# A change to a kernel

A Trainium2 kernel in Tile. Each change is traced through the code before it is run; then its result is given, and at the end why.

## The inputs

From the reference program:

~~~python
D_MODEL = 1024
BATCH = 1
SEQ = 1024
DEPTH = 1
DEC_BATCH = 8
DEC_SEQ = 1
PAST_LEN = 8192
PAGE_SIZE = 128
GLA_HEADS = 4
GLA_DK = D_MODEL // 2 // GLA_HEADS
GLA_DV = D_MODEL // GLA_HEADS
GLA_KEY_WIDTH = GLA_HEADS * GLA_DK
GLA_VAL_WIDTH = GLA_HEADS * GLA_DV
GATE_RANK = 16
GATE_TAU = 16.0
CHUNK = 64
POOL_WINDOWS = (2, 4, 8, 16)
POOL_GROUPS = 4
POOL_WIDTH = D_MODEL
POOL_GROUP_DIM = POOL_WIDTH // POOL_GROUPS
POOL_HIST = max(POOL_WINDOWS) - 1
N_MEM = 256
XA_HEADS = 4
XA_HEAD_DIM = D_MODEL // XA_HEADS
XA_WIDTH = XA_HEADS * XA_HEAD_DIM
N_BRANCH = 3
BRANCH_WIDTH = D_MODEL
EPS = 1e-6
SPLITS = (GLA_KEY_WIDTH, GLA_KEY_WIDTH, GLA_VAL_WIDTH, GLA_VAL_WIDTH, GATE_RANK,
          POOL_WIDTH, POOL_WIDTH, XA_WIDTH, XA_WIDTH, N_BRANCH * D_MODEL)
N_IN = sum(SPLITS)
kernel_name = 'gla_pool_xattn_hybrid_step'
_drawn_inputs = setup_inputs
def setup_inputs(seed: int = 0) -> dict:
    key = jax.random.key(seed)
    ks = jax.random.split(key, 24)
    f32 = jnp.float32
    nrm = lambda kk, shape, scale: jax.random.normal(kk, shape, f32) * scale
    return {
        'x_prompt': nrm(ks[0], (BATCH, SEQ, D_MODEL), 1.0),
        'x_sample': nrm(ks[1], (DEC_BATCH, DEC_SEQ, D_MODEL), 1.0),
        'mem_prompt': nrm(ks[2], (BATCH, N_MEM, D_MODEL), 1.0),
        'cache_mem_k': nrm(ks[3], (DEPTH, DEC_BATCH, N_MEM, XA_HEADS, XA_HEAD_DIM), 1.0),
        'cache_mem_v': nrm(ks[4], (DEPTH, DEC_BATCH, N_MEM, XA_HEADS, XA_HEAD_DIM), 1.0),
        'state_gla': nrm(ks[5], (DEPTH, DEC_BATCH, GLA_HEADS, GLA_DK, GLA_DV), 1.0),
        'state_pool': nrm(ks[6], (DEPTH, DEC_BATCH, POOL_HIST, POOL_WIDTH), 1.0),
        'w_in': nrm(ks[7], (DEPTH, D_MODEL, N_IN), D_MODEL ** -0.5),
        'w_a2': nrm(ks[8], (DEPTH, GATE_RANK, GLA_KEY_WIDTH), GATE_RANK ** -0.5),
        'b_a': nrm(ks[9], (DEPTH, GLA_KEY_WIDTH), 0.1),
        'gla_gain': 1.0 + nrm(ks[10], (DEPTH, GLA_VAL_WIDTH), 0.1),
        'pool_w': nrm(ks[11], (DEPTH, POOL_GROUPS, POOL_GROUP_DIM, POOL_GROUP_DIM), POOL_GROUP_DIM ** -0.5),
        'pool_scale': 1.0 + nrm(ks[12], (DEPTH, POOL_WIDTH), 0.1),
        'w_mk': nrm(ks[13], (DEPTH, D_MODEL, XA_WIDTH), D_MODEL ** -0.5),
        'w_mv': nrm(ks[14], (DEPTH, D_MODEL, XA_WIDTH), D_MODEL ** -0.5),
        'w_branch': nrm(ks[15], (DEPTH, N_BRANCH, BRANCH_WIDTH, D_MODEL), BRANCH_WIDTH ** -0.5),
        'w_out': nrm(ks[16], (DEPTH, D_MODEL, D_MODEL), D_MODEL ** -0.5),
        'norm_gain': 1.0 + nrm(ks[17], (DEPTH, D_MODEL), 0.1),
        'final_gain': 1.0 + nrm(ks[18], (D_MODEL,), 0.1),
    }
def setup_inputs(seed=0):
    import zlib
    import numpy as np
    out = dict(_drawn_inputs(seed))
    spreads = {}
    factors = {}
    for name, (base, spread) in spreads.items():
        noise = np.random.default_rng([zlib.crc32(name.encode()), seed]).standard_normal(out[name].shape)
        drawn = base * np.exp(spread * noise) if base else spread * noise
        out[name] = __import__('jax').numpy.asarray(drawn.astype(out[name].dtype))
    for name, factor in factors.items():
        out[name] = (out[name] * factor).astype(out[name].dtype)
    return out
~~~

## The kernel

This version passes the check below. Parts that the changes do not touch are left out, as marked.

~~~python
import math
from contextlib import ExitStack
import concourse.bass as bass
import concourse.tile as tile
from concourse import mybir
from concourse.masks import make_identity
from concourse._compat import with_exitstack
F32 = mybir.dt.float32
F32R = mybir.dt.float32r
I32 = mybir.dt.int32
U8 = mybir.dt.uint8
BF16 = mybir.dt.bfloat16
AF = mybir.ActivationFunctionType
ALU = mybir.AluOpType
AX = mybir.AxisListType
P = 128
D = 1024
T = 1024
NS = 8
TT = T + NS
NK = D // P
NH = 4
DK = 128
DV = 256
NM = 256
EPS = 1e-6
TAU = 16.0
CH = ((0, 384), (384, 384), (768, 264))
WINDOWS = (2, 4, 8, 16)
HIST = 15
O_Q, O_K, O_V, O_G, O_A, O_U, O_PG, O_XQ, O_XG, O_M = (
    0, 512, 1024, 2048, 3072, 3088, 4112, 5136, 6160, 7184)
EW = 1032
EXP_LN_SET = 6
SILU_C = 'reciprocal'
SILU_A = 'reciprocal'
SILU_B = 'table'
NE = 35
@with_exitstack
def trunk_kernel(ctx: ExitStack, tc: tile.TileContext,
                 x_p, x_s, mem, ck, cv, st_gla, st_pool, w_in, w_a2, b_a, gla_gain,
                 pool_w, pool_scale, w_mk, w_mv, w_branch, w_out, norm_gain, final_gain,
                 y_p, y_s, o_mk, o_mv, o_gla_p, o_pool_p, o_gla_s, o_pool_s):
    nc = tc.nc
    x_p, x_s, mem = x_p[0], x_s[:, 0, :], mem[0]
    ck, cv, st_gla, st_pool = ck[0], cv[0], st_gla[0], st_pool[0]
    w_in, w_a2, b_a, gla_gain = w_in[0], w_a2[0], b_a[0], gla_gain[0]
    pool_w, pool_scale, w_mk, w_mv = pool_w[0], pool_scale[0], w_mk[0], w_mv[0]
# ... lines 49 to 53 left out
    table = {"load": None, "others": []}
    def exp_ln_table():
        load = nc.scalar.add_instruction(mybir.InstLoadActFuncSet(
            act_func_set_id=EXP_LN_SET, name=nc.get_next_instruction_name(), engine=nc.scalar.engine,
            ins=[], outs=[]))
        for i in table["others"]:
            tc.add_manual_dep(load.ins, i.ins.name, nosync, reason="table set")
        table["load"], table["others"] = load, []
    def act(out, x, func, **kw):
        i = nc.scalar.activation(out, x, func, **kw)
        if func in (AF.Sigmoid, AF.Silu):
            table["others"].append(i)
        else:
            tc.add_manual_dep(i.ins, table["load"].ins.name, nosync, reason="table set")
    exp_ln_table()
    last = {}
    lo_eng = [nc.vector]
    cp = ctx.enter_context(tc.tile_pool(name="cp", bufs=1))
    ep = ctx.enter_context(tc.tile_pool(name="ep", bufs=NE))
    wp = ctx.enter_context(tc.tile_pool(name="wp", bufs=2))
    sp = ctx.enter_context(tc.tile_pool(name="sp", bufs=3))
    tp = ctx.enter_context(tc.tile_pool(name="tp", bufs=4))
    ps = ctx.enter_context(tc.tile_pool(name="ps", bufs=1, space=bass.MemoryType.PSUM))
    dr = ctx.enter_context(tc.tile_pool(name="dr", bufs=1, space=bass.MemoryType.DRAM))
    def PS():
        return ps.tile([P, 512], F32, tag="pp", name="pp", bufs=4)
    def PC():
        return ps.tile([P, 512], F32, tag="pc", name="pc", bufs=3)
    def PQ():
        return ps.tile([P, 512], F32, tag="pq", name="pq", bufs=1)
    def shaped(t, shape):
        n = math.prod(shape)
        t = t[:, :n]
        if len(shape) == 2:
            t = t.rearrange("p (a b) -> p a b", a=shape[0])
        elif len(shape) == 3:
            t = t.rearrange("p (a b c) -> p a b c", a=shape[0], b=shape[1])
        return t
    def E(shape, dt=F32, name="e"):
        return shaped(ep.tile([P, EW], dt, tag="e", name=name), shape)
    def KV(shape, name="kv"):
        return shaped(ep.tile([P, EW], F32, tag="kv", name=name, bufs=4), shape)
    def S(w=384, name="s"):
        return sp.tile([P, 384], F32, tag="s", name=name, bufs=3)[:, :w]
    def N(name="n"):
        return sp.tile([P, 256], F32, tag="n", name=name, bufs=2)
    def tiny(w, name="t"):
        return tp.tile([P, 16], F32, tag="t", name=name, bufs=3)[:, :w]
    def tiny2(w, name="t2"):
        return tp.tile([P, 16], F32, tag="t2", name=name, bufs=3)[:, :w]
    ident = cp.tile([P, P], F32, name="ident")
    make_identity(nc, ident)
    amask = cp.tile([P, P], U8, name="amask")
# ... lines 107 to 111 left out
    smask = cp.tile([P, 384], BF16, name="smask")
    nc.gpsimd.memset(smask, 1.0)
    nc.gpsimd.memset(smask.rearrange("p (c t) -> p c t", t=64)[:, :, 0:1], 0.0)
    epst = cp.tile([P, 4], F32, name="epst")
    nc.gpsimd.memset(epst[:, 1:2], 1.0)
    nc.gpsimd.memset(epst[:, 2:3], -0.5 * math.log(DK))
    one_c, lnq_c = epst[:, 1:2], epst[:, 2:3]
    vec = cp.tile([P, 32], F32, name="vec")
# ... lines 120 to 125 left out
    rc = cp.tile([P, 4, 16], F32, name="rc")
# ... lines 127 to 133 left out
    sel = cp.tile([P, 4, NS], F32, name="sel")
# ... lines 135 to 141 left out
    for i in range(2):
        a = cp.tile([P, P], F32, name=f"att{i}")
        nc.gpsimd.memset(a, 0.0)
        atts.append(a)
    pm = cp.tile([P, 2, NS, 32], F32, name="pm")
# ... lines 147 to 149 left out
    xq_scr = [dr.tile([NS, 256], F32, name=f"xqs{h}") for h in range(NH)]
    v_scr = [dr.tile([NS, 256], F32, name=f"vs{h}") for h in range(NH)]
    acc_scr = [[dr.tile([P, TT], F32, name=f"acc{n}_{d}") for d in range(NK)] for n in range(2)]
    def after(later, earlier):
        tc.add_manual_dep(later.ins, earlier.ins.name, nosync, reason="issue order")
    def split(dst_hi, dst_lo, src, eng=nc.vector):
        last["split"] = nc.scalar.activation(dst_hi, src, AF.Copy)
        eng.tensor_tensor(dst_lo, src, dst_hi.bitcast(F32), op=ALU.subtract)
    def split_new(t, w, name):
        hi, lo = E([w], F32R, name=name + "h"), E([w], F32R, name=name + "l")
        split(hi, lo, t)
        return hi, lo
    def load_raw(src, kb, n, alloc=None):
        raw = alloc([kb, n]) if alloc else shaped(wp.tile([P, 1024], F32, tag="wr", name="wr"), [kb, n])
        nc.sync.dma_start(out=raw, in_=src.rearrange("(k p) n -> p k n", p=P))
        return raw
    def load_w(src, kb, n, raw=None):
        if raw is None:
            raw = load_raw(src, kb, n)
        hi, lo = (shaped(wp.tile([P, 1024], F32R, tag=g, name=g), [kb, n]) for g in ("wh", "wl"))
        split(hi, lo, raw, lo_eng[0])
        return hi, lo
    def mm3(out, lh, ll, rh, rl, start, stop):
        nc.tensor.matmul(out, lhsT=lh, rhs=rh, start=start, stop=False)
        nc.tensor.matmul(out, lhsT=lh, rhs=rl, start=False, stop=False)
        nc.tensor.matmul(out, lhsT=ll, rhs=rh, start=False, stop=stop)
    def projT_k(w, rhs, evac):
        hi, lo = w
        ts = [PS() for _ in CH]
        for k in range(NK):
            for t, (c0, cw) in zip(ts, CH):
                mm3(t[:, :cw], hi[:, k, :], lo[:, k, :], rhs[k][0][:, c0:c0 + cw], rhs[k][1][:, c0:c0 + cw],
                    k == 0, k == NK - 1)
        for t, (c0, cw) in zip(ts, CH):
            evac(t[:, :cw], c0, cw)
    def projT(w, rhs, evac):
        for _ in chunks_of(w, rhs, evac):
            pass
    def chunks_of(w, rhs, evac):
        hi, lo = w
        for c0, cw in CH:
            t = PS()
            for k in range(NK):
                mm3(t[:, :cw], hi[:, k, :], lo[:, k, :], rhs[k][0][:, c0:c0 + cw], rhs[k][1][:, c0:c0 + cw],
                    k == 0, k == NK - 1)
            evac(t[:, :cw], c0, cw)
            yield
    def w_of(off):
        return load_w(w_in[:, off:off + P], NK, P)
    def proj_silu(off, dst, how):
        for _ in silu_chunks(off, dst, how):
            pass
    def silu_chunks(off, dst, how):
        def evac(t, c0, cw):
            d = dst[:, c0:c0 + cw]
            if how == "table":
                act(d, t, AF.Silu)
                return
            e = S(cw, "es")
            act(e, t, AF.Exp, scale=-1.0)
            if how == "reciprocal":
                nc.vector.tensor_scalar(e, e, 1.0, None, op0=ALU.add)
                nc.vector.reciprocal(e, e)
            else:
                act(e, e, AF.Ln, bias=one_c)
                act(e, e, AF.Exp, scale=-1.0)
            last["silu"] = nc.vector.tensor_tensor(d, t, e, op=ALU.mult)
        yield from chunks_of(w_of(off), hT, evac)
    def rstd_of(ssq, inv_n, parts=P, tiny=tiny):
        n = ssq.shape[-1]
        v = tiny(n, "rv")[:parts]
        r = tiny(n, "rr")[:parts]
        q = tiny(n, "rq")[:parts]
        nc.vector.tensor_scalar(v, ssq, inv_n, EPS, op0=ALU.mult, op1=ALU.add)
        act(r, v, AF.Ln)
        act(r, r, AF.Exp, scale=-0.5)
        nc.vector.tensor_tensor(q, r, r, op=ALU.mult)
        nc.vector.tensor_tensor(q, q, v, op=ALU.mult)
        nc.vector.tensor_scalar(q, q, -0.5, 1.5, op0=ALU.mult, op1=ALU.add)
        nc.vector.tensor_tensor(r, r, q, op=ALU.mult)
        return r
# ... lines 231 to 233 left out
    def mem_w(h):
        return [(w[i * 512:(i + 1) * 512, h * DV:(h + 1) * DV], 4, DV) for w in (w_mk, w_mv) for i in range(2)]
    raw0 = [load_raw(*a, alloc=KV) for a in mem_w(0)]
    x_t = []
    for tb in range(8):
        x = E([D], name=f"x{tb}")
        nc.sync.dma_start(out=x, in_=x_p[tb * P:(tb + 1) * P, :])
        x_t.append(x)
    xs_t = E([D], name="xs")[:NS]
    nc.sync.dma_start(out=xs_t, in_=x_s)
    memT = [E([2, 2, NM], F32R, name=f"memT{i}") for i in range(4)]
    for k2 in range(NK // 2):
        t = PC()
        for j in range(2):
            for a in range(2):
                k = 2 * k2 + j
                nc.tensor.transpose(t[:, j * NM + a * P: j * NM + (a + 1) * P], memx[a][:, k * P:(k + 1) * P], ident)
        tv = t.rearrange("p (j m) -> p j m", j=2)
        split(memT[k2][:, :, 0, :], memT[k2][:, :, 1, :], tv)
    last["mem"] = last["split"]
    mkv = []
    def mem_proj(h):
        mkv.append(E([2, 2, DV], name=f"mkv{h}"))
        for o, dst in ((0, o_mk), (1, o_mv)):
            ws = [load_w(*mem_w(h)[2 * o + i], raw=raw0[2 * o + i] if h == 0 else None) for i in range(2)]
            ts = [PS() for a in range(2)]
            for k in range(NK):
                hi, lo = ws[k // 4]
                m = memT[k // 2][:, k % 2]
                for a in range(2):
                    mm3(ts[a][:, :DV], m[:, 0, a * P:(a + 1) * P], m[:, 1, a * P:(a + 1) * P],
                        hi[:, k % 4, :], lo[:, k % 4, :], k == 0, k == NK - 1)
            for a in range(2):
                nc.scalar.activation(mkv[h][:, o, a, :], ts[a][:, :DV], AF.Copy)
            nc.gpsimd.dma_start(out=dst.rearrange("(a p) n -> p a n", p=P)[:, :, h * DV:(h + 1) * DV],
                                in_=mkv[h][:, o])
    hT = [(E([TT], F32R, name=f"hTh{k}"), E([TT], F32R, name=f"hTl{k}")) for k in range(NK)]
    ssq = cp.tile([P, 16], F32, name="ssq")
    nc.vector.memset(ssq, 1.0)
    def hT_of(k, sl, tv):
        hi, lo = hT[k][0][:, sl], hT[k][1][:, sl]
        last["norm"] = nc.scalar.activation(hi, tv, AF.Copy, scale=ngain[:, k:k + 1])
        nc.vector.scalar_tensor_tensor(lo, tv, ngain[:, k:k + 1], hi.bitcast(F32), op0=ALU.mult, op1=ALU.subtract)
    def norm_half(i):
        xt = x_t[4 * i:4 * i + 4]
        for j in range(4):
            jk = KV([D], name="junk")
            sq = nc.scalar.activation(jk, xt[j], AF.Square, accum_out=ssq[:, 4 * i + j:4 * i + j + 1])
            after(sq, last["norm" if i else "mem"])
        r = rstd_of(ssq[:, 4 * i:4 * i + 4], 1.0 / D)
        for j in range(4):
            nc.vector.tensor_scalar(xt[j], xt[j], r[:, j:j + 1], None, op0=ALU.mult)
        for k in range(NK):
            t = PC()
            for j in range(4):
                nc.tensor.transpose(t[:, j * P:(j + 1) * P], xt[j][:, k * P:(k + 1) * P], ident)
            hT_of(k, slice(512 * i, 512 * i + 512), t)
    def norm_sample():
        jk = KV([D], name="junk")
        after(nc.scalar.activation(jk[:NS], xs_t, AF.Square, accum_out=ssq[:NS, 8:9]), last["norm"])
        r = rstd_of(ssq[:NS, 8:9], 1.0 / D, NS)
        nc.vector.tensor_scalar(xs_t, xs_t, r, None, op0=ALU.mult)
        t = PQ()
        for k in range(NK):
            nc.tensor.transpose(t[:, k * NS:(k + 1) * NS], xs_t[:, k * P:(k + 1) * P], ident[:NS, :NS])
        for k in range(NK):
            hT_of(k, slice(T, TT), t[:, k * NS:(k + 1) * NS])
    def perm(ap):
        return ap.rearrange("p (j r) -> p r j", j=4)[:, 0:2, :]
    def perm8(ap):
        return ap.rearrange("p (i j) -> p i j", i=2)
    queries = {}
    def cross_q(h, i):
        if i == 0:
            queries[h] = [], tp.tile([P, 2, NS], F32, tag="xqs", name="xqs", bufs=2)
        xq, xqs = queries[h]
        xq.append([E([TT], F32R, name=f"xq{i}{j}") for j in range(2)])
        def evac(t, c0, cw):
            hi, lo = (x[:, c0:c0 + cw] for x in xq[i])
            nc.scalar.activation(hi, t, AF.Copy, scale=1.0 / 16.0)
            nc.vector.scalar_tensor_tensor(lo, t, 1.0 / 16.0, hi.bitcast(F32), op0=ALU.mult, op1=ALU.subtract)
            if c0 + cw > T:
                nc.scalar.activation(xqs[:, i], t[:, T - c0:], AF.Copy, scale=1.0 / 16.0)
        yield from chunks_of(w_of(O_XQ + h * DV + i * P), hT, evac)
    memory = {}
    def cross_memory(h):
        mk, mv = mkv[h][:, 0], mkv[h][:, 1]
        t = PC()
        for i in range(2):
            for a in range(2):
                nc.tensor.transpose(t[:, i * NM + a * P:i * NM + (a + 1) * P], mk[:, a, i * P:(i + 1) * P], ident)
        mkT = [cp.tile([P, 2, NM], F32R, tag="cw", name=f"mkT{j}", bufs=2) for j in range(2)]
        split(mkT[0], mkT[1], t.rearrange("p (i m) -> p i m", i=2))
        mvs = [m.rearrange("p (a n) -> p a n", a=2) for m in split_new(mv.rearrange("p a n -> p (a n)"), 2 * DV, "mvs")]
        memory[h] = mkT, mvs
    def cross_head(h, br):
        if h == 0:
            cross_memory(0)
            for i in range(2):
                for _ in cross_q(0, i):
                    pass
        xq, xqs = queries[h]
        mkT, mvs = memory[h]
        t = PQ()
        for i in range(2):
            nc.tensor.transpose(t[:NS, i * P:(i + 1) * P], xqs[:, i], ident)
        qn = N("qn")
        nc.vector.tensor_copy(qn[:NS], t[:NS, :DV])
        nc.gpsimd.dma_start(out=xq_scr[h], in_=qn[:NS])
        pT, sc_t = [], {}
        def scores(t2):
            t = sc_t[t2] = PC()
            for j in range(2):
                for i in range(2):
                    cs = slice((2 * t2 + j) * P, (2 * t2 + j + 1) * P)
                    mm3(t[:, j * NM:(j + 1) * NM], xq[i][0][:, cs], xq[i][1][:, cs], mkT[0][:, i], mkT[1][:, i],
                        i == 0, i == 1)
            nm = tiny(2, "nm")
            nc.vector.tensor_reduce(nm, t.rearrange("p (j m) -> p j m", j=2), axis=AX.X, op=ALU.max, negate=True)
            p = sp.tile([P, 2, NM], F32, tag="p", name="p", bufs=2)
            sm = tiny(2, "sm")
            for j in range(2):
                act(p[:, j], t[:, j * NM:(j + 1) * NM], AF.Exp, bias=nm[:, j:j + 1], accum_out=sm[:, j:j + 1])
            nc.vector.reciprocal(sm, sm)
            for j in range(2):
                nc.vector.tensor_scalar(p[:, j], p[:, j], sm[:, j:j + 1], None, op0=ALU.mult)
            sc_t[t2] = p
        def weights_t(t2):
            p = sc_t[t2]
            t = PC()
            for a in range(2):
                for j in range(2):
                    nc.tensor.transpose(t[:, (2 * a + j) * P:(2 * a + j + 1) * P], p[:, j, a * P:(a + 1) * P], ident)
            if t2 % 2 == 0:
                pT.append([E([2, 512], F32R, name=f"pT{j}") for j in range(2)])
            hi, lo = (x[:, :, 256 * (t2 % 2):256 * (t2 % 2) + 256] for x in pT[t2 // 2])
            split(hi, lo, t.rearrange("p (a t) -> p a t", a=2))
        def values(hf, i):
            t = PC()
            cs = slice(i * P, (i + 1) * P)
            for a in range(2):
                mm3(t, mvs[0][:, a, cs], mvs[1][:, a, cs], pT[hf][0][:, a], pT[hf][1][:, a], a == 0, a == 1)
            bs = br[i][:, 512 * hf:512 * hf + 512]
            nc.vector.tensor_tensor(bs, t, bs, op=ALU.mult)
        steps = [lambda: scores(0), lambda: scores(1), lambda: (weights_t(0), scores(2)),
                 lambda: (weights_t(1), scores(3)), lambda: weights_t(2), lambda: (weights_t(3), h + 1 < NH and cross_memory(h + 1)),
                 lambda: values(0, 0), lambda: values(1, 0)]
        for i in range(2):
            for work in [silu_chunks(O_XG + h * DV + i * P, br[i], SILU_C)] + ([cross_q(h + 1, i)] if h + 1 < NH else []):
                for _ in work:
                    if steps and (i or len(steps) > 2):
                        steps.pop(0)()
        for f in steps:
            f()
        values(0, 1)
        values(1, 1)
        sc = tiny2(16, "sc")
        for bp in range(4):
            if bp % 2 == 0:
                qb = KV([4, DV], name="qb")
# ... lines 394 to 397 left out
            for b in range(2):
                for a in range(2):
                    jk = N("jk")
                    i = nc.vector.tensor_tensor_reduce(jk, kc[:, b, a, :], qb[:, 2 * (bp % 2) + b, :],
                                                   scale=1.0, scalar=0.0, op0=ALU.mult, op1=ALU.add,
                                                   accum_out=sc[:, a * NS + 2 * bp + b:a * NS + 2 * bp + b + 1])
                    after(i, last["silu"])
        t = PQ()
        for a in range(2):
            nc.tensor.transpose(t[:NS, a * P:(a + 1) * P], sc[:, a * NS:(a + 1) * NS], ident)
        nm = tiny2(1, "nm")[:NS]
        nc.vector.tensor_reduce(nm, t[:NS, :NM], axis=AX.X, op=ALU.max, negate=True)
        p = N("p")[:NS]
        sm = tiny2(1, "sm")[:NS]
        act(p, t[:NS, :NM], AF.Exp, bias=nm, accum_out=sm)
        nc.vector.reciprocal(sm, sm)
        nc.vector.tensor_scalar(p, p, sm, None, op0=ALU.mult)
        t = PQ()
        for a in range(2):
            nc.tensor.transpose(t[:, a * NS:(a + 1) * NS], p[:, a * P:(a + 1) * P], ident[:NS, :NS])
        tv = t[:, :2 * NS].rearrange("p (a i j) -> p a i j", a=2, i=2)
        for i in range(2):
            nc.vector.tensor_copy(pm[:, :, 4 * i:4 * i + 4, i], tv[:, :, i, :])
        t = PQ()
        for bp in (0, 2, 1, 3):
            vc = KV([2, 2, DV], name="vc")
            for b in range(2):
                nc.sync.dma_start(out=vc[:, b], in_=cv[2 * bp + b, :, h, :].rearrange("(a p) d -> p a d", p=P))
            for a in range(2):
                for bb in range(2):
                    b = 2 * bp + bb
                    j, i = b % 4, b // 4
                    nc.tensor.matmul(t[32 * j:32 * j + 32, :DV], lhsT=pm[:, a, b, :], rhs=vc[:, bb, a, :],
                                     start=i == 0 and a == 0, stop=i == 1 and a == 1)
        cs = N("cs")
        nc.scalar.activation(cs, t[:, :DV], AF.Copy)
        t = PQ()
        for i in range(2):
            nc.tensor.transpose(t[:, i * P:(i + 1) * P], cs[:, i * P:(i + 1) * P], ident)
        for i in range(2):
            bs = perm8(br[i][:, T:TT])
            nc.vector.tensor_tensor(bs, perm(t[:, i * P:(i + 1) * P]), bs, op=ALU.mult)
    state = {}
    def gla_setup():
        exp_ln_table()
        wah = E([NK, P], F32R, name="wah")
        wal = E([NK, P], F32R, name="wal")
        war = N("war")[:, :NK * 16].rearrange("p (k n) -> p k n", k=NK)
        nc.sync.dma_start(out=war, in_=w_in[:, O_A:O_A + 16].rearrange("(k p) n -> p k n", p=P))
        for w in (wah, wal):
            nc.gpsimd.memset(w.bitcast(F32), 0.0)
        for o in (0, 32, 64):
            nc.vector.tensor_copy(wah[:, :, o:o + 16], war)
            nc.vector.tensor_tensor(wal[:, :, o:o + 16], war, wah[:, :, o:o + 16].bitcast(F32), op=ALU.subtract)
        al = E([TT], F32R, name="al")
        def evac(t, c0, cw):
            nc.scalar.activation(al[:, c0:c0 + cw], t, AF.Copy)
            nc.vector.tensor_tensor(al[64:96, c0:c0 + cw], t[64:96], al[64:96, c0:c0 + cw].bitcast(F32), op=ALU.subtract)
        projT((wah, wal), hT, evac)
        w2r = E([512], name="w2r")
        nc.gpsimd.memset(w2r, 0.0)
        for o in (0, 32, 64):
            nc.sync.dma_start(out=w2r[o:o + 16], in_=w_a2)
        w2 = cp.tile([P, 512], F32R, tag="cw", name="w2", bufs=2)
        nc.vector.tensor_copy(w2, w2r)
        nc.vector.tensor_tensor(w2[32:64], w2r[32:64], w2[32:64].bitcast(F32), op=ALU.subtract)
        state["al"], state["w2"] = al, w2
    def gla_head(h, br):
        al, w2 = state["al"], state["w2"]
        b = E([TT], name="b")
        for c0, cw in CH:
            t = PC()[:, :cw]
            nc.tensor.matmul(t, lhsT=w2[:96, h * P:(h + 1) * P], rhs=al[:96, c0:c0 + cw], start=True, stop=True)
            z = S(cw, "z")
            m = b[:, c0:c0 + cw]
# ... lines 473 to 480 left out
        bl = tp.tile([P, 16], F32, tag="bl", name="bl", bufs=2)
        nc.vector.tensor_copy(bl.rearrange("p (c e) -> p c e", e=2), b4[:, :, :, 63])
        dec = tp.tile([P, 16], F32, tag="dec", name="dec", bufs=2)
        act(dec, bl, AF.Exp, scale=1.0 / TAU)
        decp = tp.tile([P, 8], F32, tag="decp", name="decp", bufs=2)
        d2 = dec.rearrange("p (c e) -> p c e", e=2)
        nc.vector.tensor_tensor(decp, d2[:, :, 0], d2[:, :, 1], op=ALU.mult)
        blp = tp.tile([P, 16], F32, tag="blp", name="blp", bufs=1)
# ... lines 489 to 491 left out
        qs = tp.tile([P, NS], F32, tag="qs", name="qs", bufs=2)
        ks = tp.tile([P, NS], F32, tag="ks", name="ks", bufs=2)
        as_ = tp.tile([P, NS], F32, tag="as", name="as", bufs=2)
# ... lines 495 to 527 left out
        vn, on = [], []
        sq = tp.tile([P, 8], F32, tag="sq", name="sq", bufs=2)
        ws = [load_w(w_in[i * 512:(i + 1) * 512, O_V + h * DV:O_V + (h + 1) * DV], 4, DV) for i in range(2)]
        def proj_v(c0, m):
            t = PS()
            for k in range(NK):
                hi, lo = ws[k // 4]
                mm3(t[:m, :DV], hT[k][0][:, c0:c0 + m], hT[k][1][:, c0:c0 + m],
                    hi[:, k % 4, :], lo[:, k % 4, :], k == 0, k == NK - 1)
            return t[:m, :DV]
# ... lines 538 to 541 left out
        def within(pr):
            att = atts[pr % 2]
            t = PC()
            nc.tensor.matmul(t[0:64, 0:P], lhsT=ki[:, pr, 0:64], rhs=qi[:, pr, :], start=True, stop=True)
            nc.tensor.matmul(t[64:P, 0:P], lhsT=ki[:, pr, 64:P], rhs=qd[:, pr, :], start=True, stop=True)
            nc.tensor.transpose(t[:, 2 * P:3 * P], kp[:, pr, :], ident)
            nc.vector.copy_predicated(att, amask, t[:, 0:P])
            kh, kl, ah, al = (sp.tile([P, P], F32R, tag="kn", name="kn", bufs=8) for _ in range(4))
            split(kh, kl, t[:, 2 * P:3 * P])
            split(ah, al, att)
            return kh, kl, ah, al
        ahead = []
        for pr in range(9):
# ... lines 555 to 571 left out
            s2 = sp.tile([P, DV], F32, tag="st", name="st", bufs=2)
# ... lines 573 to 578 left out
            nc.vector.tensor_copy(o, to)
            jk = N("jk")
            nc.scalar.activation(jk, o, AF.Square, accum_out=sq[:, pr:pr + 1])
        nc.gpsimd.dma_start(out=o_gla_p[h], in_=st)
        for i in range(2):
            proj_silu(O_G + h * DV + i * P, br[i], SILU_A)
        for hf in range(2):
            r = rstd_of(sq[:, 4 * hf:4 * hf + 4], 1.0 / DV)
            for j in range(4):
                nc.vector.tensor_scalar(on[hf][:, j, :], on[hf][:, j, :], r[:, j:j + 1], None, op0=ALU.mult)
            for i in range(2):
                t = PC()
                for j in range(4):
                    nc.tensor.transpose(t[:, j * P:(j + 1) * P], on[hf][:, j, i * P:(i + 1) * P], ident)
# ... lines 593 to 611 left out
        sq = tiny2(1, "sq")
# ... lines 613 to 617 left out
        for i in range(2):
            nc.tensor.transpose(t[:, i * P:(i + 1) * P], os_[:, i * P:(i + 1) * P], ident)
        for i in range(2):
            bs = perm8(br[i][:, T:TT])
            nc.vector.scalar_tensor_tensor(bs, perm(t[:, i * P:(i + 1) * P]), ggain[:, 2 * h + i:2 * h + i + 1],
                                           bs, op0=ALU.mult, op1=ALU.mult)
    def pool_group(g, br):
        if g == 0 and SILU_B != "table":
            exp_ln_table()
        w = WINDOWS[g]
        hist = N("hist")
        nc.sync.dma_start(out=hist[:NS * HIST], in_=st_pool.rearrange("b j c -> (b j) c")[:, g * DV:(g + 1) * DV])
        raw = KV([2, DV], name="pwr")
        nc.sync.dma_start(out=raw, in_=pool_w[g].rearrange("(k p) n -> p k n", p=P))
        pw = [cp.tile([P, 2, DV], F32R, tag="cw", name="pw", bufs=2) for _ in range(2)]
        split(pw[0], pw[1], raw)
        diff = []
        for i in range(2):
            ue = E([TT], name="ue")
            projT(w_of(O_U + g * DV + i * P), hT,
                  lambda t, c0, cw: nc.scalar.activation(ue[:, c0:c0 + cw], t, AF.Copy))
            t = PQ()
            nc.tensor.transpose(t[:HIST + NS, 0:P], ue[:, T - HIST:TT], ident)
            nc.tensor.matmul(t[:, P:P + NS], lhsT=hist[:NS * HIST, i * P:(i + 1) * P], rhs=sel[:NS * HIST, g, :],
                             start=True, stop=True)
            hr = N("hr")
            nc.vector.tensor_copy(hr[:HIST + NS, :P], t[:HIST + NS, 0:P])
            cols = slice(g * DV + i * P, g * DV + (i + 1) * P)
            nc.gpsimd.dma_start(out=o_pool_p[:, cols], in_=hr[:HIST, :P])
            nc.gpsimd.dma_start(out=o_pool_s[:, HIST - 1, cols], in_=hr[HIST:HIST + NS, :P])
            s = ue
            step = 1
            while step < w:
                s2 = KV([TT], name="sw")
                eng = nc.gpsimd if step == 1 else nc.vector
                eng.tensor_tensor(s2[:, step:T], s[:, step:T], s[:, 0:T - step], op=ALU.add)
                nc.vector.tensor_copy(s2[:, 0:step], s[:, 0:step])
                s, step = s2, 2 * step
            d = KV([TT], name="diff")
            nc.vector.scalar_tensor_tensor(d[:, :T], s[:, :T], 1.0 / w, ue[:, :T], op0=ALU.mult, op1=ALU.subtract)
            f = tiny(16, "f")
            nc.vector.tensor_tensor(f, s[:, 0:16], rc[:, g, :], op=ALU.mult)
            nc.vector.tensor_tensor(d[:, :16], f, ue[:, 0:16], op=ALU.subtract)
            f = tiny(8, "f8")
            us = ue[:, T:TT]
            nc.vector.tensor_tensor(f, t[:, P:P + NS], us, op=ALU.add)
            nc.vector.scalar_tensor_tensor(d[:, T:TT], f, 1.0 / w, us, op0=ALU.mult, op1=ALU.subtract)
            diff.append(split_new(d, TT, f"diff{i}"))
        for i in range(2):
            proj_silu(O_PG + g * DV + i * P, br[i], SILU_B)
        for i in range(2):
            for c0, cw in CH:
                t = PC()[:, :cw]
                cs = slice(i * P, (i + 1) * P)
                for k in range(2):
                    mm3(t, pw[0][:, k, cs], pw[1][:, k, cs], diff[k][0][:, c0:c0 + cw], diff[k][1][:, c0:c0 + cw],
                        k == 0, k == 1)
                bs = br[i][:, c0:c0 + cw]
                nc.vector.scalar_tensor_tensor(bs, t, pscale[:, 2 * g + i:2 * g + i + 1], bs, op0=ALU.mult, op1=ALU.mult)
    def branch_out(n, order, br):
        sigs = {}
        def merge_proj(d, proj=projT):
            sigs[d] = []
            whole = E([TT], name="sig") if proj is projT_k else None
            def evac(t, c0, cw):
                s = S(cw, "sig") if whole is None else whole[:, c0:c0 + cw]
                act(s, t, AF.Sigmoid)
                sigs[d].append(s)
            proj(w_of(O_M + n * D + d * P), hT, evac)
        def acc_tile(d):
            if order == 0:
                return None
            acc = KV([TT], name="acc") if order == 1 or d < 4 else E([TT], name="acc")
            nc.sync.dma_start(out=acc, in_=acc_scr[order - 1][d])
            return acc
        def branch_proj(d, acc, proj=projT, out=None):
            def evac(t, c0, cw):
                s = sigs[d].pop(0)
                nc.vector.tensor_tensor(s, t, s, op=ALU.mult)
                if order > 0:
                    add = nc.gpsimd if proj is projT else nc.vector
                    add.tensor_tensor(acc[:, c0:c0 + cw], acc[:, c0:c0 + cw], s, op=ALU.add)
                    s = acc[:, c0:c0 + cw]
                if order < 2:
                    nc.gpsimd.dma_start(out=acc_scr[order][d][:, c0:c0 + cw], in_=s)
                elif out:
                    split(out[0][:, c0:c0 + cw], out[1][:, c0:c0 + cw], s)
            proj(load_w(w_branch[n][:, d * P:(d + 1) * P], NK, P), br, evac)
        lo_eng[0] = nc.gpsimd
        merge_proj(0)
        br = [split_new(b, TT, f"br{n}s{i}") for i, b in enumerate(br)]
        if order < 2:
            for d in range(NK):
                if d > 0:
                    merge_proj(d)
                branch_proj(d, acc_tile(d))
            return
        acc = [None] * NK
        for d in range(NK - 2):
            if d > 0:
# ... lines 718 to 724 left out
        mg, wo = [None] * NK, []
        def w_out_rows(k):
            raw = KV([D], name="wor")
            nc.sync.dma_start(out=raw, in_=w_out[k * P:(k + 1) * P, :])
            wo.append(split_new(raw, D, f"wo{k}"))
# ... lines 730 to 732 left out
        mg[7] = [E([TT], F32R, name=f"mg7{j}") for j in range(2)]
# ... lines 734 to 738 left out
        return mg, wo
    def branch(n, order, unit, count):
        br = []
        lo_eng[0] = nc.vector
        for i in range(count):
            pair = [E([TT], name=f"br{n}_{2 * i + j}") for j in range(2)]
            br += pair
            unit(i, pair)
        return branch_out(n, order, br)
    mem_proj(0); norm_half(0); mem_proj(1); norm_half(1); norm_sample(); mem_proj(2); mem_proj(3)
    branch(2, 0, cross_head, NH)
    gla_setup()
    branch(0, 1, gla_head, NH)
    mg, wo = branch(1, 2, pool_group, 4)
    exp_ln_table()
    fg = KV([D], name="fg")
    nc.sync.dma_start(out=fg, in_=final_gain.partition_broadcast(P))
    for tb in (0, 1, 2, 3, 4, 5, 6, 8, 7):
        m = P if tb < 8 else NS
        cols = slice(tb * P, tb * P + m)
        x = KV([D], name="xr")[:m]
        nc.sync.dma_start(out=x, in_=x_p[cols, :] if tb < 8 else x_s)
        sq = tiny(2, "sq")[:m]
        jk = E([D], name="junk")[:m]
        for hf in range(2):
            t = PS()
            hs = slice(hf * 512, (hf + 1) * 512)
            for k in range(NK):
                mm3(t[:m], mg[k][0][:, cols], mg[k][1][:, cols], wo[k][0][:, hs], wo[k][1][:, hs], k == 0, k == NK - 1)
            nc.vector.tensor_tensor(x[:, hs], t[:m], x[:, hs], op=ALU.add)
            nc.scalar.activation(jk[:, hs], x[:, hs], AF.Square, accum_out=sq[:, hf:hf + 1])
        nc.vector.tensor_tensor(sq[:, 0:1], sq[:, 0:1], sq[:, 1:2], op=ALU.add)
        r = rstd_of(sq[:, 0:1], 1.0 / D, m)
        dst = y_p[cols, :] if tb < 8 else y_s
        for hf in range(2):
            hs = slice(hf * 512, (hf + 1) * 512)
            nc.vector.scalar_tensor_tensor(x[:, hs], x[:, hs], r, fg[:m, hs], op0=ALU.mult, op1=ALU.mult)
            nc.sync.dma_start(out=dst[:, hs], in_=x[:, hs])
_INS = ['x_prompt', 'x_sample', 'mem_prompt', 'cache_mem_k', 'cache_mem_v', 'state_gla', 'state_pool',
        'w_in', 'w_a2', 'b_a', 'gla_gain', 'pool_w', 'pool_scale', 'w_mk', 'w_mv', 'w_branch', 'w_out',
        'norm_gain', 'final_gain']
_OUTS = [((1, 1024, 1024), 'float32'), ((8, 1, 1024), 'float32'),
# ... lines 781 to 783 left out
def kernel(**inputs):
# ... lines 785 to 791 left out
    for name in _INS:
        a = _np.ascontiguousarray(inputs[name])
        arrays[f"in_{name}_dram"] = a
        args.append(nc.dram_tensor(f"in_{name}_dram", a.shape, _mybir.dt.from_np(a.dtype), kind="ExternalInput").ap())
    for i, (shape, dtype) in enumerate(_OUTS):
        dt = _mybir.dt.from_np(_np.dtype(dtype))
        args.append(nc.dram_tensor(f"out_{i}_dram", shape, dt, kind="ExternalOutput").ap())
# ... lines 799 to 803 left out
~~~

## The check

Each version is built for the chip and then run in the instruction-level simulator with its race detector on. The run must end, and the outputs must be finite and agree with the reference within bounds. A version can fail by a data race, a semaphore race, a deadlock, NaN or inf, wrong values, a read of memory that it has not written, or a refusal by the build. The simulator fills memory that was never written with NaN and refuses most reads of bytes that still belong to an earlier tile. Tile gives a tile its slot at its first write; tiles of one tag take their slots in the order in which the code first writes them, while other ready work may be reordered; a deadlock over slots is found when the kernel is built.

## Change 1, to the kernel above

~~~diff
--- before.py
+++ after.py
@@ -32,10 +32,6 @@
     0, 512, 1024, 2048, 3072, 3088, 4112, 5136, 6160, 7184)
 EW = 1032
 EXP_LN_SET = 6
-SILU_C = 'reciprocal'
-SILU_A = 'reciprocal'
-SILU_B = 'table'
-NE = 35
 @with_exitstack
 def trunk_kernel(ctx: ExitStack, tc: tile.TileContext,
                  x_p, x_s, mem, ck, cv, st_gla, st_pool, w_in, w_a2, b_a, gla_gain,
@@ -69,16 +65,16 @@
     last = {}
     lo_eng = [nc.vector]
     cp = ctx.enter_context(tc.tile_pool(name="cp", bufs=1))
-    ep = ctx.enter_context(tc.tile_pool(name="ep", bufs=NE))
+    ep = ctx.enter_context(tc.tile_pool(name="ep", bufs=34))
     wp = ctx.enter_context(tc.tile_pool(name="wp", bufs=2))
     sp = ctx.enter_context(tc.tile_pool(name="sp", bufs=3))
     tp = ctx.enter_context(tc.tile_pool(name="tp", bufs=4))
     ps = ctx.enter_context(tc.tile_pool(name="ps", bufs=1, space=bass.MemoryType.PSUM))
     dr = ctx.enter_context(tc.tile_pool(name="dr", bufs=1, space=bass.MemoryType.DRAM))
     def PS():
-        return ps.tile([P, 512], F32, tag="pp", name="pp", bufs=4)
+        return ps.tile([P, 512], F32, tag="pp", name="pp", bufs=3)
     def PC():
-        return ps.tile([P, 512], F32, tag="pc", name="pc", bufs=3)
+        return ps.tile([P, 512], F32, tag="pc", name="pc", bufs=4)
     def PQ():
         return ps.tile([P, 512], F32, tag="pq", name="pq", bufs=1)
     def shaped(t, shape):
@@ -160,13 +156,13 @@
         split(hi, lo, t)
         return hi, lo
     def load_raw(src, kb, n, alloc=None):
-        raw = alloc([kb, n]) if alloc else shaped(wp.tile([P, 1024], F32, tag="wr", name="wr"), [kb, n])
+        raw = alloc([kb, n]) if alloc else shaped(wp.tile([P, 1024], F32, tag="wr", name="wr", bufs=3), [kb, n])
         nc.sync.dma_start(out=raw, in_=src.rearrange("(k p) n -> p k n", p=P))
         return raw
     def load_w(src, kb, n, raw=None):
         if raw is None:
             raw = load_raw(src, kb, n)
-        hi, lo = (shaped(wp.tile([P, 1024], F32R, tag=g, name=g), [kb, n]) for g in ("wh", "wl"))
+        hi, lo = (shaped(wp.tile([P, 1024], F32R, tag=g, name=g, bufs=2), [kb, n]) for g in ("wh", "wl"))
         split(hi, lo, raw, lo_eng[0])
         return hi, lo
     def mm3(out, lh, ll, rh, rl, start, stop):
@@ -196,23 +192,19 @@
             yield
     def w_of(off):
         return load_w(w_in[:, off:off + P], NK, P)
-    def proj_silu(off, dst, how):
-        for _ in silu_chunks(off, dst, how):
+    def proj_silu(off, dst, table_silu=False):
+        for _ in silu_chunks(off, dst, table_silu):
             pass
-    def silu_chunks(off, dst, how):
+    def silu_chunks(off, dst, table_silu=False):
         def evac(t, c0, cw):
             d = dst[:, c0:c0 + cw]
-            if how == "table":
+            if table_silu:
                 act(d, t, AF.Silu)
                 return
             e = S(cw, "es")
             act(e, t, AF.Exp, scale=-1.0)
-            if how == "reciprocal":
-                nc.vector.tensor_scalar(e, e, 1.0, None, op0=ALU.add)
-                nc.vector.reciprocal(e, e)
-            else:
-                act(e, e, AF.Ln, bias=one_c)
-                act(e, e, AF.Exp, scale=-1.0)
+            nc.vector.tensor_scalar(e, e, 1.0, None, op0=ALU.add)
+            nc.vector.reciprocal(e, e)
             last["silu"] = nc.vector.tensor_tensor(d, t, e, op=ALU.mult)
         yield from chunks_of(w_of(off), hT, evac)
     def rstd_of(ssq, inv_n, parts=P, tiny=tiny):
@@ -243,7 +235,7 @@
     nc.sync.dma_start(out=xs_t, in_=x_s)
     memT = [E([2, 2, NM], F32R, name=f"memT{i}") for i in range(4)]
     for k2 in range(NK // 2):
-        t = PC()
+        t = (PS if k2 % 2 else PC)()
         for j in range(2):
             for a in range(2):
                 k = 2 * k2 + j
@@ -315,7 +307,22 @@
             if c0 + cw > T:
                 nc.scalar.activation(xqs[:, i], t[:, T - c0:], AF.Copy, scale=1.0 / 16.0)
         yield from chunks_of(w_of(O_XQ + h * DV + i * P), hT, evac)
-    memory = {}
+    memory, deferred, state = {}, [], {}
+    def gate_input():
+        wah, wal = (shaped(wp.tile([P, 1024], F32R, tag=g, name=g, bufs=2), [NK, P]) for g in ("wh", "wl"))
+        war = N("war")[:, :NK * 16].rearrange("p (k n) -> p k n", k=NK)
+        nc.sync.dma_start(out=war, in_=w_in[:, O_A:O_A + 16].rearrange("(k p) n -> p k n", p=P))
+        for w in (wah, wal):
+            nc.gpsimd.memset(w.bitcast(F32), 0.0)
+        for o in (0, 32, 64):
+            nc.vector.tensor_copy(wah[:, :, o:o + 16], war)
+            nc.vector.tensor_tensor(wal[:, :, o:o + 16], war, wah[:, :, o:o + 16].bitcast(F32), op=ALU.subtract)
+        al = E([TT], F32R, name="al")
+        def evac(t, c0, cw):
+            nc.scalar.activation(al[:, c0:c0 + cw], t, AF.Copy)
+            nc.vector.tensor_tensor(al[64:96, c0:c0 + cw], t[64:96], al[64:96, c0:c0 + cw].bitcast(F32), op=ALU.subtract)
+        state["al"] = al
+        return chunks_of((wah, wal), hT, evac)
     def cross_memory(h):
         mk, mv = mkv[h][:, 0], mkv[h][:, 1]
         t = PC()
@@ -334,12 +341,6 @@
                     pass
         xq, xqs = queries[h]
         mkT, mvs = memory[h]
-        t = PQ()
-        for i in range(2):
-            nc.tensor.transpose(t[:NS, i * P:(i + 1) * P], xqs[:, i], ident)
-        qn = N("qn")
-        nc.vector.tensor_copy(qn[:NS], t[:NS, :DV])
-        nc.gpsimd.dma_start(out=xq_scr[h], in_=qn[:NS])
         pT, sc_t = [], {}
         def scores(t2):
             t = sc_t[t2] = PC()
@@ -375,12 +376,23 @@
                 mm3(t, mvs[0][:, a, cs], mvs[1][:, a, cs], pT[hf][0][:, a], pT[hf][1][:, a], a == 0, a == 1)
             bs = br[i][:, 512 * hf:512 * hf + 512]
             nc.vector.tensor_tensor(bs, t, bs, op=ALU.mult)
-        steps = [lambda: scores(0), lambda: scores(1), lambda: (weights_t(0), scores(2)),
+        def sample_queries():
+            t = PQ()
+            for i in range(2):
+                nc.tensor.transpose(t[:NS, i * P:(i + 1) * P], xqs[:, i], ident)
+            qn = N("qn")
+            nc.vector.tensor_copy(qn[:NS], t[:NS, :DV])
+            nc.gpsimd.dma_start(out=xq_scr[h], in_=qn[:NS])
+        steps = [lambda: scores(0), lambda: (scores(1), sample_queries()), lambda: (weights_t(0), scores(2)),
                  lambda: (weights_t(1), scores(3)), lambda: weights_t(2), lambda: (weights_t(3), h + 1 < NH and cross_memory(h + 1)),
                  lambda: values(0, 0), lambda: values(1, 0)]
-        for i in range(2):
-            for work in [silu_chunks(O_XG + h * DV + i * P, br[i], SILU_C)] + ([cross_q(h + 1, i)] if h + 1 < NH else []):
+        n_done = 0
+        for i in range(2):
+            for work in [silu_chunks(O_XG + h * DV + i * P, br[i])] + ([cross_q(h + 1, i)] if h + 1 < NH else [] if i else [gate_input()]):
                 for _ in work:
+                    n_done += 1
+                    if n_done == 5 and deferred:
+                        deferred.pop()()
                     if steps and (i or len(steps) > 2):
                         steps.pop(0)()
         for f in steps:
@@ -402,58 +414,45 @@
                                                    scale=1.0, scalar=0.0, op0=ALU.mult, op1=ALU.add,
                                                    accum_out=sc[:, a * NS + 2 * bp + b:a * NS + 2 * bp + b + 1])
                     after(i, last["silu"])
-        t = PQ()
-        for a in range(2):
-            nc.tensor.transpose(t[:NS, a * P:(a + 1) * P], sc[:, a * NS:(a + 1) * NS], ident)
-        nm = tiny2(1, "nm")[:NS]
-        nc.vector.tensor_reduce(nm, t[:NS, :NM], axis=AX.X, op=ALU.max, negate=True)
-        p = N("p")[:NS]
-        sm = tiny2(1, "sm")[:NS]
-        act(p, t[:NS, :NM], AF.Exp, bias=nm, accum_out=sm)
-        nc.vector.reciprocal(sm, sm)
-        nc.vector.tensor_scalar(p, p, sm, None, op0=ALU.mult)
-        t = PQ()
-        for a in range(2):
-            nc.tensor.transpose(t[:, a * NS:(a + 1) * NS], p[:, a * P:(a + 1) * P], ident[:NS, :NS])
-        tv = t[:, :2 * NS].rearrange("p (a i j) -> p a i j", a=2, i=2)
-        for i in range(2):
-            nc.vector.tensor_copy(pm[:, :, 4 * i:4 * i + 4, i], tv[:, :, i, :])
-        t = PQ()
-        for bp in (0, 2, 1, 3):
-            vc = KV([2, 2, DV], name="vc")
-            for b in range(2):
-                nc.sync.dma_start(out=vc[:, b], in_=cv[2 * bp + b, :, h, :].rearrange("(a p) d -> p a d", p=P))
+        def rest():
+            t = PQ()
             for a in range(2):
-                for bb in range(2):
-                    b = 2 * bp + bb
-                    j, i = b % 4, b // 4
-                    nc.tensor.matmul(t[32 * j:32 * j + 32, :DV], lhsT=pm[:, a, b, :], rhs=vc[:, bb, a, :],
-                                     start=i == 0 and a == 0, stop=i == 1 and a == 1)
-        cs = N("cs")
-        nc.scalar.activation(cs, t[:, :DV], AF.Copy)
-        t = PQ()
-        for i in range(2):
-            nc.tensor.transpose(t[:, i * P:(i + 1) * P], cs[:, i * P:(i + 1) * P], ident)
-        for i in range(2):
-            bs = perm8(br[i][:, T:TT])
-            nc.vector.tensor_tensor(bs, perm(t[:, i * P:(i + 1) * P]), bs, op=ALU.mult)
-    state = {}
+                nc.tensor.transpose(t[:NS, a * P:(a + 1) * P], sc[:, a * NS:(a + 1) * NS], ident)
+            nm = tiny2(1, "nm")[:NS]
+            nc.vector.tensor_reduce(nm, t[:NS, :NM], axis=AX.X, op=ALU.max, negate=True)
+            p = N("p")[:NS]
+            sm = tiny2(1, "sm")[:NS]
+            act(p, t[:NS, :NM], AF.Exp, bias=nm, accum_out=sm)
+            nc.vector.reciprocal(sm, sm)
+            nc.vector.tensor_scalar(p, p, sm, None, op0=ALU.mult)
+            t = PQ()
+            for a in range(2):
+                nc.tensor.transpose(t[:, a * NS:(a + 1) * NS], p[:, a * P:(a + 1) * P], ident[:NS, :NS])
+            tv = t[:, :2 * NS].rearrange("p (a i j) -> p a i j", a=2, i=2)
+            for i in range(2):
+                nc.vector.tensor_copy(pm[:, :, 4 * i:4 * i + 4, i], tv[:, :, i, :])
+            t = PQ()
+            for bp in (0, 2, 1, 3):
+                vc = KV([2, 2, DV], name="vc")
+                for b in range(2):
+                    nc.sync.dma_start(out=vc[:, b], in_=cv[2 * bp + b, :, h, :].rearrange("(a p) d -> p a d", p=P))
+                for a in range(2):
+                    for bb in range(2):
+                        b = 2 * bp + bb
+                        j, i = b % 4, b // 4
+                        nc.tensor.matmul(t[32 * j:32 * j + 32, :DV], lhsT=pm[:, a, b, :], rhs=vc[:, bb, a, :],
+                                         start=i == 0 and a == 0, stop=i == 1 and a == 1)
+            cs = N("cs")
+            nc.scalar.activation(cs, t[:, :DV], AF.Copy)
+            t = PQ()
+            for i in range(2):
+                nc.tensor.transpose(t[:, i * P:(i + 1) * P], cs[:, i * P:(i + 1) * P], ident)
+            for i in range(2):
+                bs = perm8(br[i][:, T:TT])
+                nc.vector.tensor_tensor(bs, perm(t[:, i * P:(i + 1) * P]), bs, op=ALU.mult)
+        deferred.append(rest)
     def gla_setup():
         exp_ln_table()
-        wah = E([NK, P], F32R, name="wah")
-        wal = E([NK, P], F32R, name="wal")
-        war = N("war")[:, :NK * 16].rearrange("p (k n) -> p k n", k=NK)
-        nc.sync.dma_start(out=war, in_=w_in[:, O_A:O_A + 16].rearrange("(k p) n -> p k n", p=P))
-        for w in (wah, wal):
-            nc.gpsimd.memset(w.bitcast(F32), 0.0)
-        for o in (0, 32, 64):
-            nc.vector.tensor_copy(wah[:, :, o:o + 16], war)
-            nc.vector.tensor_tensor(wal[:, :, o:o + 16], war, wah[:, :, o:o + 16].bitcast(F32), op=ALU.subtract)
-        al = E([TT], F32R, name="al")
-        def evac(t, c0, cw):
-            nc.scalar.activation(al[:, c0:c0 + cw], t, AF.Copy)
-            nc.vector.tensor_tensor(al[64:96, c0:c0 + cw], t[64:96], al[64:96, c0:c0 + cw].bitcast(F32), op=ALU.subtract)
-        projT((wah, wal), hT, evac)
         w2r = E([512], name="w2r")
         nc.gpsimd.memset(w2r, 0.0)
         for o in (0, 32, 64):
@@ -461,7 +460,7 @@
         w2 = cp.tile([P, 512], F32R, tag="cw", name="w2", bufs=2)
         nc.vector.tensor_copy(w2, w2r)
         nc.vector.tensor_tensor(w2[32:64], w2r[32:64], w2[32:64].bitcast(F32), op=ALU.subtract)
-        state["al"], state["w2"] = al, w2
+        state["w2"] = w2
     def gla_head(h, br):
         al, w2 = state["al"], state["w2"]
         b = E([TT], name="b")
@@ -581,7 +580,7 @@
             nc.scalar.activation(jk, o, AF.Square, accum_out=sq[:, pr:pr + 1])
         nc.gpsimd.dma_start(out=o_gla_p[h], in_=st)
         for i in range(2):
-            proj_silu(O_G + h * DV + i * P, br[i], SILU_A)
+            proj_silu(O_G + h * DV + i * P, br[i])
         for hf in range(2):
             r = rstd_of(sq[:, 4 * hf:4 * hf + 4], 1.0 / DV)
             for j in range(4):
@@ -622,8 +621,6 @@
             nc.vector.scalar_tensor_tensor(bs, perm(t[:, i * P:(i + 1) * P]), ggain[:, 2 * h + i:2 * h + i + 1],
                                            bs, op0=ALU.mult, op1=ALU.mult)
     def pool_group(g, br):
-        if g == 0 and SILU_B != "table":
-            exp_ln_table()
         w = WINDOWS[g]
         hist = N("hist")
         nc.sync.dma_start(out=hist[:NS * HIST], in_=st_pool.rearrange("b j c -> (b j) c")[:, g * DV:(g + 1) * DV])
@@ -664,7 +661,7 @@
             nc.vector.scalar_tensor_tensor(d[:, T:TT], f, 1.0 / w, us, op0=ALU.mult, op1=ALU.subtract)
             diff.append(split_new(d, TT, f"diff{i}"))
         for i in range(2):
-            proj_silu(O_PG + g * DV + i * P, br[i], SILU_B)
+            proj_silu(O_PG + g * DV + i * P, br[i], table_silu=True)
         for i in range(2):
             for c0, cw in CH:
                 t = PC()[:, :cw]
@@ -705,6 +702,8 @@
             proj(load_w(w_branch[n][:, d * P:(d + 1) * P], NK, P), br, evac)
         lo_eng[0] = nc.gpsimd
         merge_proj(0)
+        if deferred:
+            deferred.pop()()
         br = [split_new(b, TT, f"br{n}s{i}") for i, b in enumerate(br)]
         if order < 2:
             for d in range(NK):
@@ -745,7 +744,13 @@
             br += pair
             unit(i, pair)
         return branch_out(n, order, br)
-    mem_proj(0); norm_half(0); mem_proj(1); norm_half(1); norm_sample(); mem_proj(2); mem_proj(3)
+    mem_proj(0)
+    norm_half(0)
+    mem_proj(1)
+    norm_half(1)
+    mem_proj(2)
+    mem_proj(3)
+    norm_sample()
     branch(2, 0, cross_head, NH)
     gla_setup()
     branch(0, 1, gla_head, NH)
@@ -753,27 +758,33 @@
     exp_ln_table()
     fg = KV([D], name="fg")
     nc.sync.dma_start(out=fg, in_=final_gain.partition_broadcast(P))
-    for tb in (0, 1, 2, 3, 4, 5, 6, 8, 7):
+    order = (0, 1, 2, 3, 4, 5, 6, 8, 7)
+    for tb in order:
         m = P if tb < 8 else NS
         cols = slice(tb * P, tb * P + m)
         x = KV([D], name="xr")[:m]
         nc.sync.dma_start(out=x, in_=x_p[cols, :] if tb < 8 else x_s)
-        sq = tiny(2, "sq")[:m]
+        sq = tiny(4, "sq")[:m]
         jk = E([D], name="junk")[:m]
-        for hf in range(2):
+        parts = [(0, 512, 512), (512, 1024, 256 if tb == order[-1] else 512)]
+        n = 0
+        for a, b, step in parts:
             t = PS()
-            hs = slice(hf * 512, (hf + 1) * 512)
             for k in range(NK):
-                mm3(t[:m], mg[k][0][:, cols], mg[k][1][:, cols], wo[k][0][:, hs], wo[k][1][:, hs], k == 0, k == NK - 1)
-            nc.vector.tensor_tensor(x[:, hs], t[:m], x[:, hs], op=ALU.add)
-            nc.scalar.activation(jk[:, hs], x[:, hs], AF.Square, accum_out=sq[:, hf:hf + 1])
-        nc.vector.tensor_tensor(sq[:, 0:1], sq[:, 0:1], sq[:, 1:2], op=ALU.add)
+                mm3(t[:m], mg[k][0][:, cols], mg[k][1][:, cols], wo[k][0][:, a:b], wo[k][1][:, a:b], k == 0, k == NK - 1)
+            for c in range(a, b, step):
+                hs = slice(c, c + step)
+                nc.vector.tensor_tensor(x[:, hs], t[:m, c - a:c - a + step], x[:, hs], op=ALU.add)
+                nc.scalar.activation(jk[:, hs], x[:, hs], AF.Square, accum_out=sq[:, n:n + 1])
+                n += 1
+        for i in range(1, n):
+            nc.vector.tensor_tensor(sq[:, 0:1], sq[:, 0:1], sq[:, i:i + 1], op=ALU.add)
         r = rstd_of(sq[:, 0:1], 1.0 / D, m)
         dst = y_p[cols, :] if tb < 8 else y_s
         for hf in range(2):
             hs = slice(hf * 512, (hf + 1) * 512)
             nc.vector.scalar_tensor_tensor(x[:, hs], x[:, hs], r, fg[:m, hs], op0=ALU.mult, op1=ALU.mult)
-            nc.sync.dma_start(out=dst[:, hs], in_=x[:, hs])
+            (nc.scalar if hf else nc.sync).dma_start(out=dst[:, hs], in_=x[:, hs])
 _INS = ['x_prompt', 'x_sample', 'mem_prompt', 'cache_mem_k', 'cache_mem_v', 'state_gla', 'state_pool',
         'w_in', 'w_a2', 'b_a', 'gla_gain', 'pool_w', 'pool_scale', 'w_mk', 'w_mv', 'w_branch', 'w_out',
         'norm_gain', 'final_gain']
~~~

### Trace

1. The diff in order.
- SILU constants and `NE` go. `ep` drops from 35 to 34 slots.
- PSUM tag `pp` goes 4→3 and `pc` 3→4, with `pq` at 1.
- `wr` becomes 3 bufs; `wh`/`wl` stay 2.
- `silu_chunks` takes a flag. The memT transposes alternate PC and PS.
- `gate_input` takes wah/wal from `wh`/`wl`, and runs in cross_head(3).
- The `qn` work becomes `sample_queries` inside the steps.
- The sample tail of cross_head becomes `rest`, deferred to the next head or to `branch_out`.
- `norm_sample` moves after mem_proj(3).
- The final loop sums squares in up to three parts, and half the stores go on the scalar queue.

2. Space. `ep` loses 1032*4 = 4128 B per partition, and `wr` gains 1024*4 = 4096 B. The net is −32 B. PSUM is 3+4+1 = 8 banks, the full count. `projT_k` holds three PS tiles at once (one for each of three `CH` entries), and three exist. `mem_proj` holds two. The alternating memT tile is released by its split. Space closes.

3. SiLU. The old "reciprocal" branch is kept for the cross and gla branches, and "table" for pool. The removed `exp_ln_table()` in pool_group ran only when SILU_B was not "table", so it never ran. `SILU_*` and `NE` have no printed reader left.

4. Preamble slots of tag `e`. At the end of norm_half(0): x 4, xs 1, memT 4, mkv0 1, hT 16 = 26, with memx (allocation left out) already read. After norm_half(1) the x tiles go: xs 1, memT 4, mkv 4, hT 16 = 25. Does anything read hT columns 1024..1031 before norm_sample writes them? The first reader is cross_q(0,0) in `branch`, later in the code. `last["norm"]` is set by norm_half(1). Closed.

5. When does `gate_input` run? The list `[silu_chunks(...)] + ... [gate_input()]` is built at i=0 of h=3. `gate_input` is a plain function, so its memsets and copies run at once; silu's generator starts afterwards. First writes on `wh`: wah takes one slot, and the silu weights the other. Next comes the i=1 silu weight. It needs the slot of the first silu weight, whose three chunks are already done. No load comes between that needs a third. The memset covers all 1024 columns before the 16-column copies, so no column is unwritten. `w.bitcast(F32)` is legal for a GpSimd memset in SBUF.

6. Slots in the cross heads, h=2. At i=0 after weights_t(0): hT 16, br 5, xq(2) 4, mvs 2, pT 2, mkv3 1 = 30. cross_q(3,0) adds 2: 32. scores(3) releases xq(2): 28. weights_t(2) adds 2: 30. cross_memory(3) adds 2 and frees mkv3: 31. The i=1 br adds 1: 32. cross_q(3,1) adds 2: 34. That is full but not above 34. values(0,1) and values(1,1) then free pT and the old mvs without needing a slot. For h=1 two br fewer and mkv3 give 33; for h=0, 32.

7. h=3. When `al` is first written, at n_done=4: hT 16, br 7, xq 4, mvs 2, pT 2, al 1 = 32. scores(3) frees 4; pT adds 2, and the last br 1: 31.

8. `al` now lives through branch_out(2). At the eighth `split_new`: hT 16, finished halves 14, the last br 1, its new pair 2, al 1 = 34. It fits exactly. The last br goes once its low half is made: 33. Order 0 takes no acc tile, and `merge_proj` uses tag `s`. `w2r` in gla_setup comes when the split pairs are read out.

9. Can 34 slots starve gla_head or the last branch? In the last branch hT 16, split br 16, acc[4] and acc[5] make 34. A further `whole` tile fits only if its evac follows the last read of hT; projT_k evacuates after all its matmuls, which allows it for a last merge. gla_head and branch_out are partly left out, so nothing is guessed. This stays an open risk, with no failure shown.

10. The deferred tail. n_done runs 1..9 in heads 0, 1, 2 (3+3+3+3 = 12 there) and 9 in head 3. Head 0 finds `deferred` empty. Heads 1, 2, 3 pop the preceding head's `rest` at 5, before their own append. Head 3's is popped in `branch_out` after merge_proj(0), before `split_new` reads br. So br columns T:TT get their multiply before the split for all four heads. `rest` closes over sc, br and h of its own call; `t`, `p`, `cs` and `i` are its locals.

11. Rings held across the deferral. `sc` sits in t2 with 3 bufs. No t2 tile is taken in the next head before `rest`; `rest` takes nm and sm, which makes 3. The following sc needs the first back, and it was read at the start of `rest`. N has 2: qn at n_done=2 is sent out, then p and cs. PQ has 1: qn's tile is copied out, then four sequential tiles, each read before the next is written. In the tail's KV tiles, vc rotates over 4 with matmul readers. At `branch_out` three sig tiles sit in tag `s`, and `rest` uses none. No cycle.

12. `xqs` has 2 bufs. sample_queries(h) reads it at n_done 2, and cross_q(h+1,0) starts writing the other slot at n_done 4. The scratch write of `xq_scr[h]` still precedes the qb loads in the code; those loads are partly left out.

13. Activation tables. The last `rest` has an Exp after Sigmoid evacs with no explicit reload. Does the Exp meet the wrong set? The Trainium skill's ScalarE page warns that a missing function gives garbage silently, and states that a back-end pass puts a load before every activation that needs one. Sigmoid in this code already depends on that, having no explicit load. The gla load only orders the listed others, so no cycle of edges arises.

14. PSUM accumulation in `rest` has the same tile and order: for each 32-row quadrant j, start comes at i=0, a=0 and stop at i=1, a=1. The PQ tile owns its bank, so no other tile's start clears its bits, and its own four groups lie in different quadrants. `pm` is rewritten by head h+1 only after head h's matmuls, tracked as tile accesses.

15. Final loop. For tb other than 7: parts 0:512 and 512:1024, n=2, sq columns 0 and 1. For tb=7: columns 0:512, 512:768, 768:1024, n=3; t slices 0:256 and 256:512. Every summed column is written, and sq column 3 is never read. sq, rv, rr and rq use tag `t` with 3 bufs; rv's instruction is the last reader of sq, so rq can take its slot. The store on `nc.scalar` is a plain DMA, legal there, on disjoint columns; the x slot waits for both.

16. Weighing. The riskiest access is the late multiply of br[i][:, T:TT]; it is closed by `deferred.pop()()` ahead of the `split_new` line. The tightest place is the `e` ring, which reaches exactly 34 twice, plus the unseen parts of gla_head and the last branch. Nothing printed fails, so a pass is forecast, with a slot deadlock as the remaining danger.

Verdict before the run: it passes the check (chance of passing: 82 in 100).

### Result

The version passed the check.

## Why change 1 passed

A near version deadlocked:

~~~text
DeadlockException: Deadlock detected!
Tile rq_5992 (needed by I-5996, InstTensorTensor from kernel.py::227) is waiting for a slot of tag 't2' of pool 'tp' (bufs=3); all of that tag's slots are held by rr_5991, rv_5990, sc_2970.
Tile pp_7166 (needed by I-7167, InstMatmult from kernel.py::174) is waiting for a slot of tag 'pp' (without tag= or offset=, a tile's tag is its name) of pool 'ps' (bufs=4); all of that tag's slots are held by pp_6268, pp_7067, pp_7097, pp_7127.
[cut]
~~~

From that version to this one (the hunks that bear on the fault; 12 others are left out):

~~~diff
--- before.py
+++ after.py
@@ -33,9 +33,4 @@
 EW = 1032
 EXP_LN_SET = 6
-DEFER = 8
-SILU_C = 'reciprocal'
-SILU_A = 'reciprocal'
-SILU_B = 'table'
-NE = 35
 @with_exitstack
 def trunk_kernel(ctx: ExitStack, tc: tile.TileContext,
@@ -317,5 +308,20 @@
                 nc.scalar.activation(xqs[:, i], t[:, T - c0:], AF.Copy, scale=1.0 / 16.0)
         yield from chunks_of(w_of(O_XQ + h * DV + i * P), hT, evac)
-    memory, deferred = {}, []
+    memory, deferred, state = {}, [], {}
+    def gate_input():
+        wah, wal = (shaped(wp.tile([P, 1024], F32R, tag=g, name=g, bufs=2), [NK, P]) for g in ("wh", "wl"))
+        war = N("war")[:, :NK * 16].rearrange("p (k n) -> p k n", k=NK)
+        nc.sync.dma_start(out=war, in_=w_in[:, O_A:O_A + 16].rearrange("(k p) n -> p k n", p=P))
+        for w in (wah, wal):
+            nc.gpsimd.memset(w.bitcast(F32), 0.0)
+        for o in (0, 32, 64):
+            nc.vector.tensor_copy(wah[:, :, o:o + 16], war)
+            nc.vector.tensor_tensor(wal[:, :, o:o + 16], war, wah[:, :, o:o + 16].bitcast(F32), op=ALU.subtract)
+        al = E([TT], F32R, name="al")
+        def evac(t, c0, cw):
+            nc.scalar.activation(al[:, c0:c0 + cw], t, AF.Copy)
+            nc.vector.tensor_tensor(al[64:96, c0:c0 + cw], t[64:96], al[64:96, c0:c0 + cw].bitcast(F32), op=ALU.subtract)
+        state["al"] = al
+        return chunks_of((wah, wal), hT, evac)
     def cross_memory(h):
         mk, mv = mkv[h][:, 0], mkv[h][:, 1]
@@ -377,13 +377,20 @@
             bs = br[i][:, 512 * hf:512 * hf + 512]
             nc.vector.tensor_tensor(bs, t, bs, op=ALU.mult)
-        steps = [lambda: scores(0), lambda: scores(1), lambda: (weights_t(0), scores(2)),
+        def sample_queries():
+            t = PQ()
+            for i in range(2):
+                nc.tensor.transpose(t[:NS, i * P:(i + 1) * P], xqs[:, i], ident)
+            qn = N("qn")
+            nc.vector.tensor_copy(qn[:NS], t[:NS, :DV])
+            nc.gpsimd.dma_start(out=xq_scr[h], in_=qn[:NS])
+        steps = [lambda: scores(0), lambda: (scores(1), sample_queries()), lambda: (weights_t(0), scores(2)),
                  lambda: (weights_t(1), scores(3)), lambda: weights_t(2), lambda: (weights_t(3), h + 1 < NH and cross_memory(h + 1)),
                  lambda: values(0, 0), lambda: values(1, 0)]
         n_done = 0
         for i in range(2):
-            for work in [silu_chunks(O_XG + h * DV + i * P, br[i], SILU_C)] + ([cross_q(h + 1, i)] if h + 1 < NH else []):
+            for work in [silu_chunks(O_XG + h * DV + i * P, br[i])] + ([cross_q(h + 1, i)] if h + 1 < NH else [] if i else [gate_input()]):
                 for _ in work:
                     n_done += 1
-                    if n_done == DEFER and deferred:
+                    if n_done == 5 and deferred:
                         deferred.pop()()
                     if steps and (i or len(steps) > 2):
~~~

The place most likely to break is the deferred sample tail. `rest` keeps its head's `sc` in tag `t2`, which has 3 slots, so each `rest` must be issued before other code needs the whole ring.

In the near version `DEFER = 8`. Heads 0 to 2 yield 12 chunks, but head 3 has only two silu generators and yields 6. Head 2's `rest` is therefore not popped there. Head 3 appends its own, and the single `deferred.pop()()` in `branch_out` takes that later one. Head 2's `rest` then waits for the next branch's `branch_out`.

Before that, the gla code needs rv, rr and rq in `t2` together. The message shows this: `rq_5992` waits while `rr_5991`, `rv_5990` and `sc_2970` hold all three slots. That `sc_2970` is head 2's is likely, since only the name is printed. The `pp` wait is likely a consequence.

Here `if n_done == 5 and deferred` is reached in every head: 12, 12, 12 and 9 chunks, the 9 including `gate_input()`. At most one closure is left, and `branch_out` pops it. Moving the trigger to 5 suffices even with 6 chunks, and `gate_input` alone would reach 8; neither was run separately. The rule is slot order within a tag, given by the check; the message shows the full `t2` ring.

The trace in hindsight. Steps 10 and 11 decided it: one closure popped per head, and `sc`, nm and sm filling `t2`.

- Step 10, "n_done runs 1..9 in heads 0, 1, 2": it is 1..12; 9 belongs to head 3 alone.
- Step 12, "starts writing the other slot at n_done 4": `xqs` is written only under `c0 + cw > T`, in the third chunk, which ends with n_done 6.
- Step 4, "After norm_half(1) ... mkv 4 ... = 25": only two mkv tiles exist then, giving 23; 25 is reached only within `mem_proj(3)`.

Step 9 rested on left-out lines of gla_head and `branch_out`. The pass settles its slot doubt for the build. It does not settle the table-load point of step 13 for a chip.

To carry over. When a change defers closures to a fixed count inside a loop, count the iterations of every caller, the shortest last one included, and check that each closure is popped before later code needs all slots of a tag it still holds.
